# A change to a kernel

A Trainium2 kernel in raw Bass. Each change is traced through the code before it is run; then its result is given, and at the end why.

## The inputs

From the reference program:

~~~python
D_MODEL = 1024
BATCH = 1
SEQ = 512
DEPTH = 2
CHUNK = 64
EPS = 1e-6
HEAD_DIM = 64
A_HEADS = 8
A_KV_HEADS = 2
A_WINDOW = 128
A_WIN_CHUNKS = A_WINDOW // CHUNK
A_WIDTH = A_HEADS * HEAD_DIM
N_BUCKETS = 32
MAX_DISTANCE = 128
R_HEADS = 4
R_QK_DIM = 64
R_V_DIM = 128
R_WIDTH = R_HEADS * R_V_DIM
S_HEADS = 8
S_HEAD_DIM = 64
S_D_INNER = S_HEADS * S_HEAD_DIM
S_STATE = 64
S_GROUPS = 2
S_CONV = 4
S_XBC = S_D_INNER + 2 * S_GROUPS * S_STATE
D_MIX = A_WIDTH + R_WIDTH + S_D_INNER
IN_SPLITS = (A_HEADS * HEAD_DIM, A_KV_HEADS * HEAD_DIM, A_KV_HEADS * HEAD_DIM,
             R_HEADS * R_QK_DIM, R_HEADS * R_QK_DIM, R_WIDTH, R_WIDTH,
             S_D_INNER, S_XBC, S_HEADS)
D_IN = sum(IN_SPLITS)
FFN_DIM = 2816
FFN_CONV = 3
kernel_name = 'hybrid_swa_retention_ssd_convffn'
_drawn_inputs = setup_inputs
def setup_inputs(seed: int = 0) -> dict:
    key = jax.random.key(seed)
    ks = jax.random.split(key, 20)
    f32 = jnp.float32
    def nrm(k, shape, s):
        return jax.random.normal(k, shape, f32) * s
    x = nrm(ks[0], (BATCH, SEQ, D_MODEL), 1.0)
    w_in = nrm(ks[1], (DEPTH, D_MODEL, D_IN), D_MODEL ** -0.5)
    w_out = nrm(ks[2], (DEPTH, D_MIX, D_MODEL), D_MIX ** -0.5)
    norm_mix_g = 1.0 + nrm(ks[3], (DEPTH, D_MODEL), 0.02)
    norm_ffn_g = 1.0 + nrm(ks[4], (DEPTH, D_MODEL), 0.02)
    final_norm_g = 1.0 + nrm(ks[5], (D_MODEL,), 0.02)
    rel_bias = nrm(ks[6], (N_BUCKETS, A_HEADS), 0.5)
    attn_sinks = nrm(ks[7], (DEPTH, A_HEADS), 0.5)
    ret_gn_g = 1.0 + nrm(ks[8], (DEPTH, R_WIDTH), 0.02)
    ssm_conv_w = nrm(ks[9], (DEPTH, S_CONV, S_XBC), S_CONV ** -0.5)
    ssm_conv_b = nrm(ks[10], (DEPTH, S_XBC), 0.01)
    dt0 = jnp.exp(jax.random.uniform(ks[11], (DEPTH, S_HEADS), f32, math.log(1e-3), math.log(1e-1)))
    ssm_dt_bias = dt0 + jnp.log(-jnp.expm1(-dt0))
    ssm_A_log = jnp.log(jax.random.uniform(ks[12], (DEPTH, S_HEADS), f32, 1.0, 16.0))
    ssm_D = 1.0 + nrm(ks[13], (DEPTH, S_HEADS), 0.1)
    ssm_norm_g = 1.0 + nrm(ks[14], (DEPTH, S_D_INNER), 0.02)
    ffn_w_up = nrm(ks[15], (DEPTH, D_MODEL, 2 * FFN_DIM), D_MODEL ** -0.5)
    ffn_conv_w = nrm(ks[16], (DEPTH, FFN_CONV, FFN_DIM), FFN_CONV ** -0.5)
    ffn_conv_b = nrm(ks[17], (DEPTH, FFN_DIM), 0.01)
    ffn_w_down = nrm(ks[18], (DEPTH, FFN_DIM, D_MODEL), FFN_DIM ** -0.5)
    return {'x': x, 'w_in': w_in, 'w_out': w_out, 'norm_mix_g': norm_mix_g,
            'norm_ffn_g': norm_ffn_g, 'final_norm_g': final_norm_g, 'rel_bias': rel_bias,
            'attn_sinks': attn_sinks, 'ret_gn_g': ret_gn_g, 'ssm_conv_w': ssm_conv_w,
            'ssm_conv_b': ssm_conv_b, 'ssm_dt_bias': ssm_dt_bias, 'ssm_A_log': ssm_A_log,
            'ssm_D': ssm_D, 'ssm_norm_g': ssm_norm_g, 'ffn_w_up': ffn_w_up,
            'ffn_conv_w': ffn_conv_w, 'ffn_conv_b': ffn_conv_b, 'ffn_w_down': ffn_w_down}
def setup_inputs(seed=0):
    import zlib
    import numpy as np
    out = dict(_drawn_inputs(seed))
    spreads = {}
    factors = {'norm_ffn_g': 2.763,
     'final_norm_g': 19.777,
     'attn_sinks': 184.208,
     'ret_gn_g': 5.254,
     'ssm_conv_b': 5.392,
     'ssm_norm_g': 3.806,
     'ffn_conv_b': 8.0,
     'rel_bias': 2.868}
    for name, (base, spread) in spreads.items():
        noise = np.random.default_rng([zlib.crc32(name.encode()), seed]).standard_normal(out[name].shape)
        drawn = base * np.exp(spread * noise) if base else spread * noise
        out[name] = __import__('jax').numpy.asarray(drawn.astype(out[name].dtype))
    for name, factor in factors.items():
        out[name] = (out[name] * factor).astype(out[name].dtype)
    return out
~~~

## The kernel

This version passes the check below. Parts that the changes do not touch are left out, as marked.

~~~python
import math
import concourse.bass as bass
from concourse import mybir
from contextlib import ExitStack
DEPTH = 2
D, S, P = 1024, 512, 128
KD = D // P
FFN = 2816
FT = FFN // P
HALVES = ((0, 12), (12, 10))
BLK = 128
NB = S // BLK
CH = 64
NCH = S // CH
EPS = 1e-6
NEG = -1e30
TINY = 1e-30
SLOTS = 4
POOL_SQUARES = 2
U_CONV, U_K, U_V, U_Q, U_RK, U_RQ, U_RV = (0, 1, 2, 3, 5, 7), 4, 6, 8, 12, 14, 16
GROUP = 4
U_Z, U_RG = (20, 21, 22, 23), (24, 25, 26, 27)
N_IN = 28
U_OUT = N_IN
U_UP = [U_OUT + 24, 0]
U_DN = [U_UP[0] + 2 * HALVES[0][1], 0]
U_UP[1] = U_DN[0] + 8
U_DN[1] = U_UP[1] + 2 * HALVES[1][1]
N_UNITS = U_DN[1] + 8
N_EV = N_UNITS - 2
def unit_tiles():
    return [8] * N_IN + [4] * 24 + [8] * 24 + [12] * 8 + [8] * 20 + [10] * 8
def segments():
    units, unit_end = [None] * GROUP, [5, 6, 7, 11]
    pack_end = {0: 1, 1: 2, 2: 3, 3: 4, 4: 8, 5: 9, 6: 10, 7: 11}
    at, n = GROUP * KD, 11
    for tiles in unit_tiles()[GROUP:]:
        runs, k = [], 0
        while k < tiles:
            m = min(4 - at % 4, tiles - k)
            n += 1
# ... lines 42 to 47 left out
SEGS, UNIT_END, PACK_END, N_SEGS = segments()
N_PACKS = len(PACK_END)
SEG0 = 5
SCHEDULE = (
# ... lines 52 to 57 left out
def step_of(name):
    head = name.rstrip("0123456789")
    return head, int(name[len(head):]) if len(name) > len(head) else 0
BANKS = {
# ... lines 62 to 65 left out
def bank_uses():
    count, number = [0] * 6, {}
    for name in SCHEDULE + ["FNORM"]:
        head, idx = step_of(name)
        banks = (5,) if name == "FNORM" else BANKS.get(head, ())
        for i, b in enumerate(banks):
            if idx == NB - 1 and (head, b) in (("SB", 1), ("RB", 5)):
                continue
            number[(name, i)] = count[b]
            count[b] += 1
    return number, count
BANK_USE, BANK_TOTAL = bank_uses()
ACT_LINKS = 5
DVE_LINKS = 82
KB = 256
OFF = {}
def lay(name, at, size):
    OFF[name] = (at, at + size)
    return at + size
_a = lay("xs", 0, 8 * KB)
_a = lay("bc", _a, 4 * KB)
_a = lay("xdt", _a, 2 * KB)
_a = lay("xdec", _a, 2 * KB)
_a = lay("lm", _a, 8 * KB)
_a = lay("cs", _a, 4 * KB)
_a = lay("hst", _a, 2 * KB)
_a = lay("btok", _a, S)
_a = lay("cbm", _a, 2 * S)
_a = lay("dts", _a, S)
_a = lay("crows", _a, 2 * P)
_a = lay("aq", _a, 8 * KB)
_a = lay("ak", _a, CH + S)
_a = lay("av", _a, CH + S)
_a = lay("vwin", _a, 4 * P)
_a = lay("lg", _a, 4 * KB)
_a = lay("pt", _a, 4 * KB)
_a = lay("rk", _a, 4 * KB)
_a = lay("rq", _a, 4 * KB)
ARENA = _a
lay("relh", 0, 8 + 191)
lay("relt", KB, 191)
lay("vtok", OFF["xdec"][0], 8 * KB)
lay("kd", OFF["xdt"][0], KB)
lay("qd", OFF["xdt"][0] + KB, KB)
lay("rpt", OFF["bc"][0], 2 * KB)
lay("rst", OFF["bc"][0] + 2 * KB, KB)
lay("ry", OFF["aq"][0], 8 * KB)
lay("sg", OFF["xs"][0], 8 * KB)
lay("fpad", 0, 2 + S)
lay("fy", 1024, S)
lay("fs", 1536, S)
lay("fb", 2048, S)
lay("fg", 2560, S)
assert OFF["vtok"][1] <= OFF["hst"][0]
def build(nc, a, out):
    f32, f32r = mybir.dt.float32, mybir.dt.float32r
    ALU, ACT, AX = mybir.AluOpType, mybir.ActivationFunctionType, mybir.AxisListType
    with ExitStack() as ctx:
        def sb(name, shape, dt=f32):
            return ctx.enter_context(nc.sbuf_tensor(name, shape, dt))
        def sem(name):
            return ctx.enter_context(nc.semaphore(name))
# ... lines 128 to 130 left out
        w_raw = sb("w_raw", [P, SLOTS, 512])
        w_hi, w_lo = sb("w_hi", [P, SLOTS, 512], f32r), sb("w_lo", [P, SLOTS, 512], f32r)
        wdt_raw = sb("wdt_raw", [P, DEPTH * 64])
        wdt_g = sb("wdt_g", [P, KD, 32])
        arena = sb("arena", [P, ARENA])
        rstd, ssq = sb("rstd", [P, S]), sb("ssq", [P, S])
        sq = sb("sq", [P, 2, S])
# ... lines 138 to 150 left out
        scratch = nc.dram_tensor("rel_scratch", (8, 64 * 192), f32, kind="Internal").ap()
        cum_rows = nc.dram_tensor("cum_rows", (8, S), f32, kind="Internal").ap()
        exp_rows = nc.dram_tensor("exp_rows", (8, S), f32, kind="Internal").ap()
        def ar(name, *dims):
            lo, hi = OFF[name]
            v = arena[:, lo:hi]
            if len(dims) == 1:
                return v.rearrange("p (a b) -> p a b", a=dims[0])
            if len(dims) == 2:
                return v.rearrange("p (a b c) -> p a b c", a=dims[0], b=dims[1])
            return v
        xs = ar("xs", 4)
        bcT = ar("bc", 2)
        xdt, xdec = ar("xdt"), ar("xdec")
        lms = arena[:, OFF["lm"][0]:OFF["lm"][1]].rearrange("p (b g j s) -> p b g j s", b=2, g=2, j=4)
        css = ar("cs", 2, 4)
        hst, btok, cbm = ar("hst", 2), ar("btok"), ar("cbm", 2, NB)
        dts, crows = ar("dts"), ar("crows", 2)
        aq = ar("aq", NCH)
        ak, av = ar("ak"), ar("av")
        vwin = ar("vwin", 2, 2)
        lg = ar("lg")
        pt = ar("pt", 2)
        rk, rq = ar("rk", 2), ar("rq", 2)
        vtok = ar("vtok", NB, 4)
        kd, qd, rpt, rst = ar("kd"), ar("qd", 2), ar("rpt", 4), ar("rst", 2)
        ry, sg = ar("ry", 4), ar("sg", 4)
        fpad, fy, fs, fb, fg = (ar(n) for n in ("fpad", "fy", "fs", "fb", "fg"))
        relw, relh = ar("relh")[0:32, 0:8], ar("relh")[0:32, 8:]
        relt = ar("relt")[0:8, :]
        yt = arena[:, 0:KD * S].rearrange("p (o s) -> p o s", o=KD)
        dense = [ctx.enter_context(nc.psum_tensor(f"dense{i}", [P, 512], f32)) for i in range(2)]
        M = [ctx.enter_context(nc.psum_tensor(f"mix{i}", [P, 512], f32)) for i in range(6)]
        raw_loaded = [sem(f"raw_loaded{i}") for i in range(SLOTS)]
        hi_ready, lo_ready = sem("w_hi_ready"), sem("w_lo_ready")
        run_done = sem("run_done")
        evac, group_evac = sem("unit_evacuated"), sem("group_unit_evacuated")
        m_ready = [sem(f"mix{i}_ready") for i in range(6)]
        m_free = [sem(f"mix{i}_free") for i in range(6)]
        x_loaded, c_loaded = [sem(f"x_loaded{o}") for o in range(KD)], sem("consts_loaded")
        p_loaded, rel_loaded = sem("params_loaded"), sem("rel_loaded")
        rows_done, cum_written = sem("rows_done"), sem("cum_written")
        bc_loaded = [sem(f"bc_loaded{i}") for i in range(2)]
        ec_loaded = [sem(f"ec_loaded{i}") for i in range(2)]
        h_hi_ready, h_lo_ready = sem("h_hi_ready"), sem("h_lo_ready")
        sq_ready, ssq_added, rstd_ready = sem("sq_ready"), sem("ssq_added"), sem("rstd_ready")
        pool_sq_ready = sem("pool_sq_ready")
        dchain, achain = sem("vector_chain"), sem("scalar_chain")
        wdt_ready, dts_done, dt_in = sem("wdt_ready"), sem("dts_done"), sem("dt_in")
        conv_summed, conv_done = sem("conv_summed"), sem("conv_done")
        dt_exp, dt_one, dt_ln, dt_done = sem("dt_exp"), sem("dt_one"), sem("dt_ln"), sem("dt_done")
        wdec_in, wdec_exp, cdec_done = sem("wdec_in"), sem("wdec_exp"), sem("cdec_done")
# ... lines 203 to 206 left out
        grs, gn_done, s_hi, s_lo = sem("group_rs"), sem("group_normed"), sem("ssd_hi"), sem("ssd_lo")
        lg_in, lg_exp, p_done = sem("lg_in"), sem("lg_exp"), sem("p_done")
        a_hi, a_lo = sem("att_hi"), sem("att_lo")
        rot_done = sem("rot_done")
        qd_done, y_sum = sem("qd_done"), sem("ssd_y_summed")
        g_silu, r_sq, r_rs, rn_done = sem("g_silu"), sem("r_sq"), sem("r_rs"), sem("rn_done")
        r_hi, r_lo = sem("ret_hi"), sem("ret_lo")
        f_scaled, f_conv, f_silu = sem("f_scaled"), sem("f_conv"), sem("f_silu")
        f_prod, f_hi, f_lo = sem("f_prod"), sem("f_hi"), sem("f_lo")
        relt_mm, relt_ready, rel_written = sem("relt_mm"), sem("relt_ready"), sem("rel_written")
        bias_loaded, setup_done = sem("bias_loaded"), sem("setup_done")
        y_ready, stored = sem("y_ready"), sem("stored")
        block = ctx.enter_context(nc.Block())
        def bank(b, parts):
            return M[b][:, :].rearrange("p (a c) -> p a c", a=parts)
        def ready(name, i, l):
            return l * BANK_TOTAL[BANKS_OF(name)[i]] + BANK_USE[(name, i)] + 1
        @block.sync
        def _(sp):
            sp.dma_start(p_all[:, :], a["params"]).then_inc(p_loaded, 16)
            sp.dma_start(ar("relh")[0:32, :], a["rel"]).then_inc(rel_loaded, 16)
            for o in range(KD):
                sp.dma_start(x[:, o, :], a["xT"][o]).then_inc(x_loaded[o], 16)
                if o < SLOTS:
                    sp.dma_start(w_raw[:, o, :], a["w"][o]).then_inc(raw_loaded[o], 16)
            sp.dma_start(wdt_raw[:, :], a["wdt"]).then_inc(c_loaded, 16)
            sp.dma_start(c_all[:, :], a["consts"]).then_inc(c_loaded, 16)
            sp.wait_ge(relt_ready, 1)
            sp.dma_start(scratch.rearrange("h (q r) -> h q r", r=192)[:, :, 0:191],
                         relt.unsqueeze(1).broadcast_to([8, CH, 191])).then_inc(rel_written, 16)
            def biases():
                sp.wait_ge(rel_written, 16)
                for h in range(8):
                    t, hh = h // 2, h % 2
                    shear = scratch[h:h + 1, 63:63 + CH * 191].rearrange("o (q r) -> (o q) r", r=191)
                    sp.dma_start(bias[64 * hh:64 * hh + 64, t, :], shear[:, 0:P]).then_inc(bias_loaded, 16)
            for l in range(DEPTH):
                def weights(g0, g1):
                    with sp.Fori(g0, g1) as i:
                        for s in range(SLOTS):
                            sp.wait_ge(lo_ready, i * SLOTS + (l * N_PACKS + SLOTS + s + 1))
                            sp.dma_start(w_raw[:, s, :], a["w"][i * SLOTS + (l * N_PACKS + SLOTS + s)])\
                                .then_inc(raw_loaded[s], 16)
                def spread(n):
                    c = slice(BLK * n, BLK * n + BLK)
                    sp.dma_start(lms[:, n % 2].rearrange("p g j s -> p (g j) s"),
                                 cum_rows[:, c].unsqueeze(0).broadcast_to([P, 8, BLK])).then_inc(bc_loaded[n % 2], 16)
                    if n:
                        for g in range(2):
                            sp.dma_start(css[64 * g:64 * g + 64, n % 2],
                                         exp_rows[4 * g:4 * g + 4, c].unsqueeze(0).broadcast_to([64, 4, BLK]))\
                                .then_inc(ec_loaded[n % 2], 16)
                weights(0, 1)
                if l == 0:
                    biases()
                weights(1, 5)
                sp.wait_ge(rows_done, l + 1)
                sp.wait_ge(m_free[5], ready("CM", 1, l) + 1)
                for i, rows in enumerate((cum_rows, exp_rows)):
                    for b in range(NB):
                        sp.dma_start(rows[:, BLK * b:BLK * b + BLK], crows[32 * b:32 * b + 8, i, :])\
                            .then_inc(cum_written, 16)
                sp.wait_ge(cum_written, (l + 1) * (16 * 2 * NB))
                spread(0)
                spread(1)
                weights(5, 7)
                sp.wait_ge(m_ready[4], ready("SB0", 1, l))
                sp.wait_ge(m_ready[5], ready("SB0", 2, l))
                spread(2)
                weights(7, 8)
                sp.wait_ge(m_ready[4], ready("SB1", 1, l))
                sp.wait_ge(m_ready[5], ready("SB1", 2, l))
                spread(3)
                weights(8, N_PACKS // SLOTS)
            for o in range(KD):
                sp.wait_ge(y_ready, o + 1)
                sp.dma_start(out[o], yt[:, o, :]).then_inc(stored, 16)
            sp.wait_ge(stored, 16 * KD)
        @block.gpsimd
        def _(pool):
            nc.gpsimd.memset(tok[:, :], 0.0).then_inc(lo_ready, SLOTS)
            for o in range(POOL_SQUARES):
                pool.wait_ge(x_loaded[o], 16)
                nc.gpsimd.tensor_tensor(ssq[:, :] if o == 0 else sq[:, o % 2, :], x[:, o, :], x[:, o, :],
                                        ALU.mult).then_inc(pool_sq_ready, 1)
            with pool.Fori(0, DEPTH * N_PACKS // SLOTS + 1) as i:
                for s in range(SLOTS):
                    pool.wait_ge(hi_ready, i * SLOTS + s + 1)
                    nc.gpsimd.tensor_tensor(w_lo[:, s, :], w_raw[:, s, :], w_hi[:, s, :].bitcast(f32),
                                            ALU.subtract).then_inc(lo_ready, 1)
        @block.scalar
        def _(act):
            links = [0]
            base = [0]
            def link(ins):
                links[0] += 1
                ins.then_inc(achain, 1)
                act.wait_ge(achain, base[0] + links[0])
            def high_tile(e, o):
                nc.scalar.activation(h_hi[:, o, :], x[:, o, :], ACT.Copy,
                                     scale=gcol(e, o)).then_inc(h_hi_ready, 1)
            def square_tile(e, o):
                if o >= 3:
                    act.wait_ge(ssq_added, e * 7 + o - 2)
                dst = ssq[:, :] if o == 0 else sq[:, o % 2, :]
                nc.scalar.activation(dst, x[:, o, :], ACT.Square).then_inc(sq_ready, 1)
            def norm_tile(e, o, l_evac):
                act.wait_ge(evac, l_evac)
                high_tile(e, o)
                square_tile(e, o)
            def rms(e, name, l):
                act.wait_ge(m_ready[5], ready(name, 0, l))
                nc.scalar.activation(rstd[:, :], M[5][:, :], ACT.Ln, scale=1.0 / D,
                                     bias=par["eps"][:, 0:1]).then_inc(m_free[5], 1)
                act.wait_ge(m_free[5], ready(name, 0, l) + 1)
                nc.scalar.activation(rstd[:, :], rstd[:, :], ACT.Exp, scale=-0.5).then_inc(rstd_ready, 1)
            def gcol(e, o):
                return par["g"][:, bass.ds(e * KD + o, 1)]
            nc.scalar.preload_act_table(ACT.Exp)
            act.wait_ge(p_loaded, 16)
            for o in range(KD):
                act.wait_ge(x_loaded[o], 16)
                high_tile(0, o)
                if o < SLOTS:
                    act.wait_ge(raw_loaded[o], 16)
                    nc.scalar.activation(w_hi[:, o, :], w_raw[:, o, :], ACT.Copy).then_inc(hi_ready, 1)
                if o > POOL_SQUARES:
                    square_tile(0, o - 1)
            square_tile(0, KD - 1)
            act.wait_ge(c_loaded, 16 * N_CONST_LOADS)
            with act.Fori(0, DEPTH) as l:
                base[0] = l * ACT_LINKS
                links[0] = 0
                packs = [SLOTS]
                def hi_pack(slot, group, free):
                    act.wait_ge(raw_loaded[slot], (l * (N_PACKS // SLOTS) + group + 1) * 16)
                    act.wait_ge(run_done, l * N_SEGS + (SEG0 + free))
                    nc.scalar.activation(w_hi[:, slot, :], w_raw[:, slot, :], ACT.Copy).then_inc(hi_ready, 1)
                def hi_to(last):
                    while packs[0] <= last:
                        p = packs[0]
                        hi_pack(p % SLOTS, p // SLOTS, PACK_END[p - SLOTS])
                        packs[0] += 1
                def conv_silu(n):
                    t = U_CONV.index(n)
                    dst = bcT[:, t, :] if t < 2 else xs[:, t - 2, :]
                    act.wait_ge(conv_summed, l * 6 + t + 1)
                    nc.scalar.activation(dst, dst, ACT.Silu).then_inc(conv_done, 1)
                def split_from(dst, src, done):
                    nc.scalar.activation(dst, src, ACT.Copy).then_inc(done, 1)
                for name in SCHEDULE:
                    step, n = step_of(name)
# ... lines 359 to 368 left out
                    elif step == "D":
# ... lines 370 to 376 left out
                        elif n in U_Z:
# ... lines 378 to 382 left out
                            if t >= 2:
                                act.wait_ge(m_ready[4], ready("SN0", 0, l))
                            nc.scalar.activation(sq[:, t % 2, :], xs[:, t, :], ACT.Square).then_inc(z_sq, 1)
                        elif n in U_RG:
                            t = U_RG.index(n)
# ... lines 388 to 401 left out
                    elif step == "CM":
                        act.wait_ge(m_ready[5], ready(name, 1, l))
                        nc.scalar.activation(crows[:, 0, :], M[5][:, 0:P], ACT.Copy).then_inc(rows_done, 1)
                        nc.scalar.activation(crows[:, 1, :], M[5][:, 0:P], ACT.Exp).then_inc(m_free[5], 1)
                    elif step == "TOL":
# ... lines 407 to 413 left out
                    elif step == "BC":
                        act.wait_ge(m_ready[0], ready(name, 0, l))
                        nc.scalar.activation(btok, M[0][:, :], ACT.Copy).then_inc(m_free[0], 1)
                    elif step == "SA":
                        for g in range(2):
# ... lines 419 to 431 left out
                    elif step == "AS":
                        act.wait_ge(m_ready[4], ready(name, 2, l))
                        nc.scalar.activation(vwin[:, n % 2, :, :], M[4][:, 0:2 * P].rearrange(
                            "p (c d) -> p c d", c=2), ACT.Copy).then_inc(m_free[4], 1)
                        act.wait_ge(lg_in, l * 4 + n + 1)
                        link(nc.scalar.activation(sk[:, :], sk[:, :], ACT.Exp))
                        nc.scalar.activation(lg, lg, ACT.Exp).then_inc(lg_exp, 1)
                    elif step == "AT":
                        for c in range(2):
                            act.wait_ge(m_ready[2 + c], ready(name, c, l))
                            nc.scalar.activation(pt[:, c, :], M[2 + c][:, :], ACT.Copy).then_inc(m_free[2 + c], 1)
                    elif step == "AV":
                        act.wait_ge(m_ready[2], ready(name, 0, l))
# ... lines 445 to 447 left out
                    elif step == "RV":
                        act.wait_ge(m_ready[5], ready(name, 0, l))
                        nc.scalar.activation(vtok[:, :, n, :], bank(5, 4), ACT.Copy).then_inc(m_free[5], 1)
                    elif step == "RB":
                        for j in range(2):
                            act.wait_ge(m_ready[3 + j], ready(name, j, l))
                            dst = ar("ry", 2, 2)[:, :, j, BLK * n:BLK * n + BLK]
                            nc.scalar.activation(dst, M[3 + j][:, 0:2 * P].rearrange("p (t s) -> p t s", t=2),
                                                 ACT.Copy).then_inc(m_free[3 + j], 1)
                    elif step == "RN":
                        if n == 0:
                            act.wait_ge(m_free[4], ready("RB3", 1, l) + 1)
                            for j in range(2):
                                nc.scalar.activation(sq[:, j, :], ry[:, j, :], ACT.Square).then_inc(r_sq, 1)
                        for j in range(2):
                            act.wait_ge(m_ready[j], ready(name, j, l))
# ... lines 464 to 469 left out
                        if n == 0:
                            for j in range(2):
                                nc.scalar.activation(sq[:, j, :], ry[:, 2 + j, :], ACT.Square).then_inc(r_sq, 1)
                    elif step == "RX":
                        act.wait_ge(rn_done, l * 4 + n + 1)
# ... lines 475 to 506 left out
        def _(dve):
            V = nc.vector
            links = [0]
            base = [0]
            def link(ins):
                links[0] += 1
                ins.then_inc(dchain, 1)
                dve.wait_ge(dchain, base[0] + links[0])
            def gcol(e, o):
                return par["g"][:, bass.ds(e * KD + o, 1)]
            for i in range(6):
                V.memset(rstd[:, i:i + 1], 0.0).then_inc(m_free[i], 1)
            V.memset(rstd[:, 6:7], 0.0).then_inc(evac, 2)
            V.memset(rstd[:, 7:8], 0.0).then_inc(sq_ready, POOL_SQUARES)
            for i in range(2):
                link(V.memset(pad[:, i, 0:3], 0.0))
            link(V.memset(wdt_g[:, :, :], 0.0))
            dve.wait_ge(relt_mm, 1)
            V.tensor_copy(relt, dense[0][0:8, 0:191]).then_inc(relt_ready, 1)
            dve.wait_ge(p_loaded, 16)
            def low_tile(e, o):
                dve.wait_ge(h_hi_ready, e * 8 + o + 1)
                V.scalar_tensor_tensor(h_lo[:, o, :], x[:, o, :], gcol(e, o), h_hi[:, o, :].bitcast(f32),
                                       ALU.mult, ALU.subtract).then_inc(h_lo_ready, 1)
            def sum_tile(e, o):
                dve.wait_ge(sq_ready, e * 8 + o + 1)
                if o > 1:
                    dve.wait_ge(ssq_added, e * 7 + o - 1)
                V.tensor_tensor(ssq[:, :], ssq[:, :], sq[:, o % 2, :], ALU.add).then_inc(ssq_added, 1)
            def norm_tile(e, o):
                low_tile(e, o)
                if o:
                    sum_tile(e, o)
            for o in range(KD):
                low_tile(0, o)
                if o == POOL_SQUARES:
                    dve.wait_ge(pool_sq_ready, POOL_SQUARES)
                if o > 1:
                    sum_tile(0, o - 1)
            sum_tile(0, KD - 1)
            dve.wait_ge(c_loaded, 16 * N_CONST_LOADS)
            with dve.Fori(0, DEPTH) as l:
                base[0] = l * DVE_LINKS
                links[0] = 3
                def lo_from(dst, src, hi, done):
                    V.tensor_tensor(dst, src, hi.bitcast(f32), ALU.subtract).then_inc(done, 1)
                def conv(n):
                    t = U_CONV.index(n)
                    dst = bcT[:, t, :] if t < 2 else xs[:, t - 2, :]
                    taps = par["sconv"]
                    link(V.tensor_scalar(dst, pad[:, n % 2, 3:3 + S], taps[:, bass.ds(l * 30 + t * 5 + 3, 1)],
                                         taps[:, bass.ds(l * 30 + t * 5 + 4, 1)], ALU.mult, ALU.add))
                    for k in (2, 1, 0):
                        ins = V.scalar_tensor_tensor(
                            dst, pad[:, n % 2, k:k + S], taps[:, bass.ds(l * 30 + t * 5 + k, 1)],
                            dst, ALU.mult, ALU.add)
                        if k:
                            link(ins)
                    ins.then_inc(conv_summed, 1)
                V.memset(ak[:, 0:CH], 0.0)
                V.memset(av[:, 0:CH], 0.0)
                V.tensor_tensor(wdt_g[:, :, 0:8],
                                wdt_raw[:, bass.ds(l * 64, 64)].rearrange("p (k h) -> p k h", h=8),
                                par["g"][:, bass.ds(l * 2 * KD, KD)].unsqueeze(2).broadcast_to([P, KD, 8]),
                                ALU.mult).then_inc(wdt_ready, 1)
                for name in SCHEDULE:
# ... lines 573 to 585 left out
                    elif step == "D":
# ... lines 587 to 604 left out
                        if n >= N_IN:
                            o = (n - N_IN) % 8
                            V.tensor_tensor(x[:, o, :], d[:, :], x[:, o, :], ALU.add).then_inc(evac, 1)
                            if n > N_IN + 16:
                                norm_tile(l * 2 + 1, o - 1)
# ... lines 610 to 627 left out
                    elif step == "TK":
                        dve.wait_ge(m_ready[4], ready(name, 0, l))
                        V.tensor_tensor(dt_v[:, :].rearrange("p (b h) -> p b h", h=8),
                                        M[4][:, 0:32].rearrange("p (b h) -> p b h", h=8),
                                        par["dtb"][:, bass.ds(l * 8, 8)].unsqueeze(1).broadcast_to([P, NB, 8]),
                                        ALU.add).then_inc(m_free[4], 1)
                        dve.wait_ge(m_free[4], ready(name, 0, l) + 1)
                        V.tensor_scalar(dt_a[:, :], dt_v[:, :], 0.0, None, ALU.max).then_inc(dt_in, 1)
                    elif step == "DTB":
                        dve.wait_ge(dt_exp, l + 1)
                        V.tensor_scalar(dt_u[:, :], dt_e[:, :], 1.0, None, ALU.add).then_inc(dt_one, 1)
                        link(V.tensor_scalar(dt_w[:, :], dt_e[:, :], 1.0, -1.0, ALU.add, ALU.add))
                        link(V.tensor_scalar(dt_w[:, :], dt_w[:, :], TINY, None, ALU.add))
# ... lines 641 to 650 left out
                    elif step == "CM":
# ... lines 652 to 654 left out
                        dve.wait_ge(m_free[4], ready(name, 0, l) + 1)
                        V.tensor_tensor(wdec[:, :], lastb[:, :], tok[:, 32:64], ALU.subtract).then_inc(wdec_in, 1)
                    elif step == "TOL":
                        dve.wait_ge(wdec_exp, l + 1)
                        link(V.tensor_tensor(wdec[:, :], wdec[:, :], tok[:, 0:32], ALU.mult))
                        for g in range(2):
                            dve.wait_ge(m_ready[2 + g], ready("BC", 1 + g, l))
                            V.tensor_tensor(cbm[:, g], bank(2 + g, NB), consts["causal"][:, :].unsqueeze(1)
                                            .broadcast_to([P, NB, P]), ALU.mult).then_inc(m_free[2 + g], 1)
                    elif step == "SA":
                        def heads(t, at):
                            return t[:, at:at + 8].unsqueeze(2).broadcast_to([P, 8, 64])
# ... lines 667 to 678 left out
                        if n:
                            dve.wait_ge(ec_loaded[n % 2], l * (64 if n % 2 else 32) + (64 if n == 3 else 32))
                            cs = css[:, n % 2]
                            V.tensor_tensor(cs, cs, bcT[:, 1, BLK * n:BLK * n + BLK].unsqueeze(1)
                                            .broadcast_to([P, 4, P]), ALU.mult).then_inc(cs_done, 1)
                        for g in range(2):
                            dve.wait_ge(l_exp, l * 8 + 2 * n + g + 1)
# ... lines 686 to 689 left out
                    elif step == "SB":
                        last = n == NB - 1
                        if not last:
# ... lines 693 to 696 left out
                            else:
                                dve.wait_ge(cdec_done, l * 2 + 2)
                                link(V.tensor_tensor(new.rearrange("p (j d) -> p j d", j=4),
                                                     hst[:, n % 2, :].rearrange("p (j d) -> p j d", j=4),
                                                     cdec[:, n, :].unsqueeze(2).broadcast_to([P, 4, 64]),
                                                     ALU.mult))
                                V.tensor_tensor(new, new, M[1][:, 0:256], ALU.add).then_inc(m_free[1], 1)
                        for g in range(2):
                            dve.wait_ge(m_ready[4 + g], ready(name, 1 + g, l))
                            for j in range(2):
                                t = 2 * g + j
                                c = xs[:, t, BLK * n:BLK * n + BLK]
                                ins = V.scalar_tensor_tensor(c, c, dvec[:, bass.ds(l, 1), t],
                                                             M[4 + g][:, P * j:P * j + P], ALU.mult, ALU.add)
                                ins.then_inc(y_sum if j == 0 else m_free[4 + g], 1)
                    elif step == "SX":
                        dve.wait_ge(grs, l * 2 + n + 1)
# ... lines 714 to 720 left out
                    elif step == "AS":
# ... lines 722 to 725 left out
                        for g in range(2):
                            dve.wait_ge(m_ready[g], ready(name, g, l))
                            b2 = bias[:, 2 * g:2 * g + 2, :].rearrange("p m k -> p (m k)")
                            V.scalar_tensor_tensor(
                                lg[:, 512 * g:512 * g + 512].rearrange("p (c k) -> p c k", c=2),
                                bank(g, 2), 64.0 ** -0.5, b2.unsqueeze(1).broadcast_to([P, 2, 256]),
                                ALU.mult, ALU.add).then_inc(m_free[g], 1)
                        dve.wait_ge(m_free[0], ready(name, 0, l) + 1)
                        dve.wait_ge(m_free[1], ready(name, 1, l) + 1)
# ... lines 735 to 744 left out
                        V.tensor_tensor(l3, l3, mx[:, :].unsqueeze(2).broadcast_to([P, 8, P]),
                                        ALU.subtract).then_inc(lg_in, 1)
                    elif step == "AX":
                        l3 = lg.rearrange("p (r k) -> p r k", k=P)
# ... lines 749 to 754 left out
                    elif step == "AV":
                        for c in range(2):
# ... lines 757 to 761 left out
                            V.tensor_tensor(m_lo[:, 4:8, at:at + CH], src,
                                            m_hi[:, 4:8, at:at + CH].bitcast(f32), ALU.subtract)\
                                .then_inc(m_free[2] if c else a_lo, 1)
                    elif step == "RP":
                        r = (rk if n < 2 else rq)[:, n % 2, :]
# ... lines 767 to 774 left out
                        dve.wait_ge(m_free[4], ready(name, 0, l) + 1)
                        V.tensor_tensor(r, r, rot[:, :], ALU.add).then_inc(rot_done, 1)
                    elif step == "RA":
                        dve.wait_ge(m_ready[0], ready(name, 0, l))
# ... lines 779 to 816 left out
                for half, (g0, ng) in enumerate(HALVES):
                    k0 = links[0]
                    e0 = UNIT_END[U_UP[half] - 1]
                    with dve.Fori(0, ng) as i:
# ... lines 821 to 831 left out
                        V.scalar_tensor_tensor(fy, fpad[:, 0:S], par["fconv"][:, bass.ds(fi * 4, 1)],
                                               fy, ALU.mult, ALU.add).then_inc(f_conv, 1)
                        dve.wait_ge(run_done, l * N_SEGS + (SEG0 + e0 + 4) + i * 4)
                        V.tensor_tensor(fb, dense[1][:, :], rstd[:, :], ALU.mult).then_inc(evac, 1)
# ... lines 836 to 840 left out
                        V.tensor_tensor(m_lo[:, bass.ds(i, 1), :], fg.unsqueeze(1),
                                        m_hi[:, bass.ds(i, 1), :].bitcast(f32), ALU.subtract).then_inc(f_lo, 1)
                    links[0] = k0 + ng
                    for n in range(U_DN[half], U_DN[half] + 8):
                        o = n - U_DN[half]
                        dve.wait_ge(run_done, l * N_SEGS + (SEG0 + UNIT_END[n]))
                        V.tensor_tensor(x[:, o, :], dense[n % 2][:, :], x[:, o, :], ALU.add).then_inc(evac, 1)
                        if half == 1 and o:
                            norm_tile(l * 2 + 2, o - 1)
                norm_tile(l * 2 + 2, KD - 1)
                assert links[0] == 3 + DVE_LINKS, links
            dve.wait_ge(rstd_ready, 2 * DEPTH + 1)
            for o in range(KD):
                V.scalar_tensor_tensor(yt[:, o, :], x[:, o, :], par["g"][:, 2 * DEPTH * KD + o:2 * DEPTH * KD + o + 1],
                                       rstd[:, :], ALU.mult, ALU.mult).then_inc(y_ready, 1)
        @block.tensor
        def _(pe):
            T = nc.tensor
            def mm(dst, lhsT, rhs, start=True, stop=True):
                return T.matmul(dst, lhsT, rhs, start=start, stop=stop)
            pe.wait_ge(rel_loaded, 16)
            mm(dense[0][0:8, 0:191], relw, relh).then_inc(relt_mm, 1)
            mm(dense[1][0:8, 0:8], relw, relw).then_inc(run_done, SEG0)
            pe.wait_ge(relt_ready, 1)
            def unit(bankno, number, runs, src_hi, src_lo, wait_for_tile=None):
                pe.wait_ge(evac, number + 1)
                d = dense[bankno][:, :]
                last = runs[-1][3] + runs[-1][4] - 1
                for slot, pack, t0, k0, m in runs:
                    pe.wait_ge(hi_ready, pack + 1)
                    for j in range(m):
                        w = w_hi[:, slot, P * (t0 + j):P * (t0 + j) + P]
# ... lines 873 to 876 left out
                        mm(d, w, src_lo(k), start=False, stop=False)
                    pe.wait_ge(lo_ready, pack + 1 + SLOTS)
                    for j in range(m):
                        k = k0 + j
# ... lines 881 to 883 left out
            def h_tile(event):
                def wait(k):
                    pe.wait_ge(h_hi_ready, event * 8 + k + 1)
                    pe.wait_ge(h_lo_ready, event * 8 + k + 1)
                return wait
            h_src = (lambda k: h_hi[:, k, :], lambda k: h_lo[:, k, :])
            def m_src(t0):
                return (lambda k: m_hi[:, t0 + k, :], lambda k: m_lo[:, t0 + k, :])
            def norm(e, name, l):
                pe.wait_ge(c_loaded, 16 * N_CONST_LOADS)
                pe.wait_ge(ssq_added, e * 7 + 7)
                take(name, 0, l)
                mm(M[5][:, :], ones[:, :], ssq[:, :]).then_inc(m_ready[5], 1)
            def take(name, i, l):
                pe.wait_ge(m_free[BANKS_OF(name)[i]], ready(name, i, l))
            with pe.Fori(0, DEPTH) as l:
                def dense_unit(n, src, wait_for_tile=None):
                    runs = [(p % SLOTS, l * N_PACKS + p, t0, k0, m) for p, t0, k0, m in SEGS[n]]
                    unit(n % 2, l * N_EV + n - 2, runs, *src, wait_for_tile)
                group_banks = (dense[0], dense[1], M[2], M[3])
                def group_mm(u, k, low, start=False, stop=False):
                    w = (w_lo if low else w_hi)[:, k % SLOTS, P * u:P * u + P]
                    d = group_banks[u][:, :]
                    ins = mm(d, w, h_hi[:, k, :], start, stop)
                    return ins if low else mm(d, w, h_lo[:, k, :], False, False)
                def group_pack(k):
                    h_tile(l * 2)(k)
                    pe.wait_ge(hi_ready, l * N_PACKS + k + 1)
                    for u in range(GROUP):
                        if k == 0 and u < 2:
# ... lines 914 to 916 left out
                        group_mm(u, k, False, start=k == 0)
                    pe.wait_ge(lo_ready, l * N_PACKS + k + 1 + SLOTS)
                    for u in range(GROUP):
                        ins = group_mm(u, k, True)
                    ins.then_inc(run_done, 1)
                def group_unit(u):
                    for k in range(SLOTS, KD):
                        h_tile(l * 2)(k)
                        pe.wait_ge(hi_ready, l * N_PACKS + k + 1)
                        group_mm(u, k, False)
                        if u == GROUP - 1:
                            group_mm(u, k, True, stop=k == KD - 1).then_inc(run_done, 1)
                    if u < GROUP - 1:
                        for k in range(SLOTS, KD):
                            pe.wait_ge(lo_ready, l * N_PACKS + k + 1 + SLOTS)
                            ins = group_mm(u, k, True, stop=k == KD - 1)
                        ins.then_inc(run_done, 1)
                def ret_tile(k):
                    pe.wait_ge(r_lo, l * 4 + k + 1)
                for name in SCHEDULE:
# ... lines 937 to 1030 left out
                    elif step == "SN":
                        pe.wait_ge(z_sq, l * 4 + 2 * n + 2)
                        take(name, 0, l)
                        mm(M[4][:, :], ones[:, :], sq[:, 0, :], True, False)
                        mm(M[4][:, :], ones[:, :], sq[:, 1, :], False, True).then_inc(m_ready[4], 1)
                    elif step == "AS":
                        pe.wait_ge(evac, l * N_EV + U_RK)
# ... lines 1038 to 1126 left out
                    elif step == "RN":
                        for j in range(2):
                            pe.wait_ge(r_sq, l * 4 + 2 * n + j + 1)
                            take(name, j, l)
                            mm(M[j][:, :], ones[:, :], sq[:, j, :]).then_inc(m_ready[j], 1)
                for half, (g0, ng) in enumerate(HALVES):
                    p0 = SEGS[U_UP[half]][0][0]
                    def up(u, i):
                        runs = [(2 * u + s, l * N_PACKS + (p0 + 2 * u + s) + i * 4, 0, 4 * s, 4) for s in range(2)]
                        unit(u, l * N_EV + (U_UP[half] - 2 + u) + i * 2, runs, *h_src,
                             h_tile(l * 2 + 1) if half == 0 and u == 0 else None)
                    def g_tile(k):
                        if k in (0, ng - 1):
                            pe.wait_ge(f_lo, l * FT + (g0 + ng - 1 + (k > 0)))
# ... lines 1141 to 1152 left out
CONSTS = {"ident": P, "ones": P, "center": P, "perm": P, "sel": 8, "causal": P, "cos": S, "sin": S,
          "decin": 4 * P, "qdec": 2 * P, "kdec": 4, "gch": 2}
PARAMS = {"g": (2 * DEPTH + 1) * KD, "sconv": DEPTH * 30, "sng": DEPTH * 4, "gng": DEPTH * 4,
          "fconv": DEPTH * FT * 4, "D": DEPTH * 4, "sinks": DEPTH * 4, "dtb": DEPTH * 8, "alog": DEPTH * 8, "eps": 1}
N_CONST_LOADS = 2
def pieces(tile, widths):
    at, views = 0, {}
    for n, w in widths.items():
        views[n] = tile[:, at:at + w]
        at += w
    return views
def BANKS_OF(name):
    if name == "FNORM":
        return BANKS["NORM"]
    head, _ = step_of(name)
    return BANKS[head]
def constants():
# ... lines 1170 to 1183 left out
    c["cos"] = np.tile(np.cos(ang.astype(np.float64)), (4, 1)).astype(f)
    c["sin"] = np.tile(np.sin(ang.astype(np.float64)), (4, 1)).astype(f)
# ... lines 1186 to 1218 left out
    def unit(w, out_cols):
        tiles.extend(w[P * k:P * k + P][:, out_cols] for k in range(w.shape[0] // P))
# ... lines 1221 to 1235 left out
    tiles.extend(np.zeros((P, P), np.float32) for _ in range(4 * SLOTS))
    t = np.stack(tiles).reshape(-1, 4, P, P)
    return np.ascontiguousarray(t.transpose(0, 2, 1, 3)).reshape(-1, P, 512)
def lay_out(i):
    import numpy as np
    def arr(n):
        return np.asarray(i[n])
    def by_feature(v):
        return np.ascontiguousarray(v.reshape(v.shape[0], -1, P).transpose(2, 0, 1)).reshape(P, -1)
# ... lines 1245 to 1263 left out
    for n, v in (("dtb", "ssm_dt_bias"), ("alog", "ssm_A_log")):
        p[n] = np.tile(arr(v).reshape(1, -1), (P, 1))
# ... lines 1266 to 1268 left out
def kernel(**inputs):
# ... lines 1270 to 1275 left out
    a = {n: nc.dram_tensor("in_" + n, v.shape, f32, kind="ExternalInput").ap() for n, v in arrays.items()}
    out = nc.dram_tensor("out_y", (KD, P, S), f32, kind="ExternalOutput").ap()
# ... lines 1278 to 1282 left out
~~~

## The check

Each version is built for the chip and then run in the instruction-level simulator with its race detector on. The run must end, and the outputs must be finite and agree with the reference within bounds. A version can fail by a data race, a semaphore race, a deadlock, NaN or inf, wrong values, a read of memory that it has not written, or a refusal by the build. The simulator fills memory that was never written with NaN and refuses most reads of bytes that still belong to an earlier tile.

## Change 1, to the kernel above

~~~diff
--- before.py
+++ after.py
@@ -17,6 +17,7 @@
 TINY = 1e-30
 SLOTS = 4
 POOL_SQUARES = 2
+FIRST_LOADS = "x0 w0 x1 x2 x3 w1 x4 x5 w2 x6 x7 w3".split()
 U_CONV, U_K, U_V, U_Q, U_RK, U_RQ, U_RV = (0, 1, 2, 3, 5, 7), 4, 6, 8, 12, 14, 16
 GROUP = 4
 U_Z, U_RG = (20, 21, 22, 23), (24, 25, 26, 27)
@@ -178,6 +179,7 @@
         fpad, fy, fs, fb, fg = (ar(n) for n in ("fpad", "fy", "fs", "fb", "fg"))
         relw, relh = ar("relh")[0:32, 0:8], ar("relh")[0:32, 8:]
         relt = ar("relt")[0:8, :]
+        sq0 = arena[:, 4 * KB:4 * KB + KD * S].rearrange("p (o s) -> p o s", o=KD)
         yt = arena[:, 0:KD * S].rearrange("p (o s) -> p o s", o=KD)
         dense = [ctx.enter_context(nc.psum_tensor(f"dense{i}", [P, 512], f32)) for i in range(2)]
         M = [ctx.enter_context(nc.psum_tensor(f"mix{i}", [P, 512], f32)) for i in range(6)]
@@ -225,15 +227,18 @@
         def _(sp):
             sp.dma_start(p_all[:, :], a["params"]).then_inc(p_loaded, 16)
             sp.dma_start(ar("relh")[0:32, :], a["rel"]).then_inc(rel_loaded, 16)
-            for o in range(KD):
-                sp.dma_start(x[:, o, :], a["xT"][o]).then_inc(x_loaded[o], 16)
-                if o < SLOTS:
-                    sp.dma_start(w_raw[:, o, :], a["w"][o]).then_inc(raw_loaded[o], 16)
+            for name in FIRST_LOADS:
+                i = int(name[1:])
+                if name[0] == "x":
+                    sp.dma_start(x[:, i, :], a["xT"][i]).then_inc(x_loaded[i], 16)
+                else:
+                    sp.dma_start(w_raw[:, i, :], a["w"][i]).then_inc(raw_loaded[i], 16)
             sp.dma_start(wdt_raw[:, :], a["wdt"]).then_inc(c_loaded, 16)
             sp.dma_start(c_all[:, :], a["consts"]).then_inc(c_loaded, 16)
-            sp.wait_ge(relt_ready, 1)
-            sp.dma_start(scratch.rearrange("h (q r) -> h q r", r=192)[:, :, 0:191],
-                         relt.unsqueeze(1).broadcast_to([8, CH, 191])).then_inc(rel_written, 16)
+            def spread_bias():
+                sp.wait_ge(relt_ready, 1)
+                sp.dma_start(scratch.rearrange("h (q r) -> h q r", r=192)[:, :, 0:191],
+                             relt.unsqueeze(1).broadcast_to([8, CH, 191])).then_inc(rel_written, 16)
             def biases():
                 sp.wait_ge(rel_written, 16)
                 for h in range(8):
@@ -258,8 +263,11 @@
                                 .then_inc(ec_loaded[n % 2], 16)
                 weights(0, 1)
                 if l == 0:
+                    spread_bias()
+                weights(1, 2)
+                if l == 0:
                     biases()
-                weights(1, 5)
+                weights(2, 5)
                 sp.wait_ge(rows_done, l + 1)
                 sp.wait_ge(m_free[5], ready("CM", 1, l) + 1)
                 for i, rows in enumerate((cum_rows, exp_rows)):
@@ -285,15 +293,20 @@
         @block.gpsimd
         def _(pool):
             nc.gpsimd.memset(tok[:, :], 0.0).then_inc(lo_ready, SLOTS)
+            def low(s, pack):
+                pool.wait_ge(hi_ready, pack + 1)
+                nc.gpsimd.tensor_tensor(w_lo[:, s, :], w_raw[:, s, :], w_hi[:, s, :].bitcast(f32),
+                                        ALU.subtract).then_inc(lo_ready, 1)
             for o in range(POOL_SQUARES):
                 pool.wait_ge(x_loaded[o], 16)
                 nc.gpsimd.tensor_tensor(ssq[:, :] if o == 0 else sq[:, o % 2, :], x[:, o, :], x[:, o, :],
                                         ALU.mult).then_inc(pool_sq_ready, 1)
-            with pool.Fori(0, DEPTH * N_PACKS // SLOTS + 1) as i:
+                low(o, o)
+            for s in range(POOL_SQUARES, SLOTS):
+                low(s, s)
+            with pool.Fori(1, DEPTH * N_PACKS // SLOTS + 1) as i:
                 for s in range(SLOTS):
-                    pool.wait_ge(hi_ready, i * SLOTS + s + 1)
-                    nc.gpsimd.tensor_tensor(w_lo[:, s, :], w_raw[:, s, :], w_hi[:, s, :].bitcast(f32),
-                                            ALU.subtract).then_inc(lo_ready, 1)
+                    low(s, i * SLOTS + s)
         @block.scalar
         def _(act):
             links = [0]
@@ -324,15 +337,18 @@
                 return par["g"][:, bass.ds(e * KD + o, 1)]
             nc.scalar.preload_act_table(ACT.Exp)
             act.wait_ge(p_loaded, 16)
-            for o in range(KD):
-                act.wait_ge(x_loaded[o], 16)
-                high_tile(0, o)
-                if o < SLOTS:
-                    act.wait_ge(raw_loaded[o], 16)
-                    nc.scalar.activation(w_hi[:, o, :], w_raw[:, o, :], ACT.Copy).then_inc(hi_ready, 1)
-                if o > POOL_SQUARES:
-                    square_tile(0, o - 1)
-            square_tile(0, KD - 1)
+            def first_square(o):
+                nc.scalar.activation(sq0[:, o, :], x[:, o, :], ACT.Square).then_inc(sq_ready, 1)
+            for name in FIRST_LOADS:
+                i = int(name[1:])
+                if name[0] == "x":
+                    act.wait_ge(x_loaded[i], 16)
+                    high_tile(0, i)
+                else:
+                    act.wait_ge(raw_loaded[i], 16)
+                    nc.scalar.activation(w_hi[:, i, :], w_raw[:, i, :], ACT.Copy).then_inc(hi_ready, 1)
+                if i >= POOL_SQUARES and name[0] == "x":
+                    first_square(i)
             act.wait_ge(c_loaded, 16 * N_CONST_LOADS)
             with act.Fori(0, DEPTH) as l:
                 base[0] = l * ACT_LINKS
@@ -537,13 +553,20 @@
                 low_tile(e, o)
                 if o:
                     sum_tile(e, o)
+            def first_sum(o):
+                if o < POOL_SQUARES:
+                    dve.wait_ge(pool_sq_ready, o + 1)
+                dve.wait_ge(sq_ready, o + 1)
+                if o > 1:
+                    dve.wait_ge(ssq_added, o - 1)
+                src = sq[:, o % 2, :] if o < POOL_SQUARES else sq0[:, o, :]
+                V.tensor_tensor(ssq[:, :], ssq[:, :], src, ALU.add).then_inc(ssq_added, 1)
             for o in range(KD):
                 low_tile(0, o)
-                if o == POOL_SQUARES:
-                    dve.wait_ge(pool_sq_ready, POOL_SQUARES)
-                if o > 1:
-                    sum_tile(0, o - 1)
-            sum_tile(0, KD - 1)
+                if o > 2:
+                    first_sum(o - 2)
+            first_sum(KD - 2)
+            first_sum(KD - 1)
             dve.wait_ge(c_loaded, 16 * N_CONST_LOADS)
             with dve.Fori(0, DEPTH) as l:
                 base[0] = l * DVE_LINKS
~~~

### Trace

1. Hunks in order.
   - Constant `FIRST_LOADS`: six-way interleave of x0..x7 and w0..w3.
   - `sq0`: view of `arena`, floats 1024 to 5120, as [P, 8, 512].
   - SP: first loads follow `FIRST_LOADS`. The `scratch` store moves into `spread_bias()`, after `weights(0, 1)`. `biases()` moves behind a new `weights(1, 2)`, and `weights(2, 5)` follows.
   - Pool: `low(s, pack)`; packs 0 to 3 are peeled off and interleaved with the two squares, and the loop starts at 1.
   - ACT: start-up order follows `FIRST_LOADS`; squares 2..7 go to `sq0` without the `ssq_added` wait.
   - DVE: `first_sum` replaces `sum_tile(0, ·)` and lags by two tiles.

2. Load order. In `FIRST_LOADS` the x names run 0..7 and the w names 0..3, each exactly once. `x_loaded[i]` and `raw_loaded[i]` are per tile, so each gets 16 from one DMA. ACT increments `h_hi_ready` in x order and `hi_ready` in w order, so `h_hi_ready >= o + 1` and `hi_ready >= pack + 1` still name the right tile. Totals are 8 and 4, as before.

3. Pool by hand. The memset gives `lo_ready` 4. Then come square 0, `low(0, 0)` waiting `hi_ready >= 1`, square 1, `low(1, 1)` waiting 2, and lows 2 and 3 waiting 3 and 4. `lo_ready` reaches 8. The loop's first trip i=1 waits 5..8, and its last trip is i = DEPTH*N_PACKS//SLOTS, the old last. Could Pool and ACT now block each other? ACT's start-up loop waits only on DMA semaphores, so `hi_ready` comes without Pool. DVE's wait on `pool_sq_ready` 2 needs only the params, x0, w0 and x1 loads and ACT's w0 copy. There is no cycle.

4. ACT squares. The condition `i >= POOL_SQUARES and name[0] == "x"` gives i = 2..7, six increments of `sq_ready`. With DVE's `then_inc(sq_ready, POOL_SQUARES)` the total is 8, so event 1's base `e * 8` still fits. Each square has its own 512 floats, so dropping the `ssq_added` wait loses no protection of a two-slot ring.

5. DVE sums. Trips o=3..7 call `first_sum(1)` to `first_sum(5)`, then 6 and 7: seven sums, `ssq_added` 7, which `e * 7 + 7` in `norm` expects.
   - `first_sum(1)` waits `pool_sq_ready >= 2`, covering both `ssq` and `sq[:, 1]`.
   - `first_sum(2)` waits `sq_ready >= 3` (2 from DVE plus square 2) and `ssq_added >= 1`.
   - `first_sum(7)` waits 8 and 6. It reads `sq0[:, 7]`, written by the sixth ACT square.
   Every read-modify-write of `ssq` waits for the previous one to complete.

6. Is `sq_ready` now a semaphore race? DVE's +2 and ACT's +1s come from two engines, and ACT no longer follows `ssq_added` between them. Could three ACT increments satisfy `>= 3` without DVE's +2? The waiter is DVE itself, whose memset lies before the `link` waits on `dchain`. The Trainium skill describes the VectorE queue as strict FIFO. The +2 is therefore in before any of these waits, so value o+1 always requires ACT's first o-1 squares, which ACT makes in FIFO order. The earlier code also left ACT's first square unordered against the +2, so the kind of overlap is not new. The wait has one meaning.

7. Placement of `sq0`. With KB = 256: xs 0..2048, bc ..3072, xdt ..3584, xdec ..4096, lm ..6144. Used tiles 2..7 occupy 2048..5120, inside bc, xdt, xdec and lm. Does it hit start-up data? `relh` is 0..199 and `relt` 256..447, both below 2048. `ak` and `av`, which DVE memsets at the loop start, begin at 12032. `crows` ends at 9984. None overlaps.

8. Later writers of 2048..5120.
   - `conv` writes `bcT`, over tiles 2 and 3 of `sq0`, on DVE, which has waited `ssq_added >= 6` before its last sum.
   - `conv_silu` follows `conv_summed` from DVE.
   - `lms` starts at 4096, tiles 6 and 7, and is written by DMA in `spread(0)`. SP first waits `rows_done` and `m_free[5]` for CM. Those come from ACT after `m_ready[5]`; ACT's `rms` waits the norm matmul, which waited `ssq_added >= 7`. All reads of `sq0` are complete by then.
   - ACT's later writes of `vtok` come in the schedule, with `rms` in the chain; the exact place of NORM in `SCHEDULE` is left out.

9. Removed ACT waits on `ssq_added`: did they order anything else? They tied ACT to DVE's initial memsets of `rstd`. ACT first writes `rstd` in `rms`, after `m_ready[5]`, which needs `ssq_added` 7 and hence those memsets. Closed.

10. The moved `relt` store. `weights(0, 1)` waits `lo_ready` 5..8, supplied by step 3 without DVE's schedule. Then `relt_ready` is met by the PE matmul and DVE copy, neither of which needs SP beyond the `rel` DMA. `weights(1, 2)` waits 9..12, the lows of packs 4..7. Their `hi_pack` waits use PACK_END 1..4, which are the four `group_pack` increments. `group_pack` needs h tiles, packs 0..3 and free banks; part of it is left out. Nothing printed there needs `bias_loaded`, so delaying `biases()` past it creates no printed cycle.

11. Does the later store let something overwrite `relt` (256..447, inside xs tile 0) first? `conv(2)` writes that tile. Before the change SP issued the store without waiting for it before `weights(0, 1)`, and units 0..3 need only packs 0..7, so SP's own `rel_written` wait could not order `conv(2)`. The order has to come from a wait on the store in the left-out consumer lines, and a wait on `rel_written` is equally valid for a later issue. Such a wait cannot deadlock, because the store depends on nothing DVE does in its schedule. The deciding line is not visible.

12. Shear reads. `biases()` still waits `rel_written >= 16` before reading `scratch`, and `bias_loaded` still totals 128. `l` is a Python integer on SP, so both guarded calls are emitted once.

13. Weighing. No certain fault emerges. The riskiest new access is the ACT square into `sq0` over bc, xdt, xdec and lm; it is closed by `pe.wait_ge(ssq_added, e * 7 + 7)` and the chain to `rows_done`. The remaining doubt is the unseen guard between the `relt` store and xs tile 0, and the two-engine `sq_ready`. The forecast is a pass.

Verdict before the run: it passes the check (chance of passing: 83 in 100).

### Result

The version failed with a data race.

~~~text
RaceCondition: Single-core race (core 0)
WRITE(arena) without proper synchronization with prior op READ(arena) that updates rel_written to 16, but this WRITE only waited on rel_written >= 0. The prior op is SDMA packets on HWDGE queue of SP (qSPDynamicHW) engines 0,1,2,3,4,5,6,7 (#20 on engine 0).
Prior Instruction I-84 :  SP DMACopy wait:S[relt_ready]>=1 out=[dt.float32@rel_scratch_set:[[192, 512], [1, 1], [1, 191]]] in=[dt.float32@arena_set+256:[[17792, 8], [0, 64], [1, 191]]] queue=qSPDynamicHW mode=Copy oob_is_err=True cce_op=AluOpType.bypass single_packet=False ant_dge_precooked=False  update:S[rel_written]+=16
Current Instruction I-2286 : DVE TensorScalarPtr out=[dt.float32@arena_set:[[17792, 128], [1, 512]]] in=[dt.float32@pad_set+3:[[1032, 128], [1, 512]], dt.float32@params_set:R[DVE_tmp_2291][[341, 128], [1, 1]], dt.float32@params_set:R[DVE_tmp_2297][[341, 128], [1, 1]]] op0=AluOpType.mult reverse0=False op1=AluOpType.add reverse1=False apply_transpose=False is_tensor_scalar_addr=False is_scalar_tensor_tensor=False is_tensor_tensor_scan=False negate_second_output=False  update:S[vector_chain]++1
~~~

## Trying a fix

The store I-84 reads `relt`, `arena` floats 256 to 446, and raises `rel_written` by 16. I-2286, DVE's first tap of `conv(2)`, writes `xs` tile 0, floats 0 to 511, having waited on `rel_written` for nothing. Step 11 assumed an unseen wait. Previously the store preceded the loads of packs 4 to 7 on the SP queue; within a ring a later write follows an earlier read, so `raw_loaded` for those packs, which units 0 to 3 need, also covered the store's read. Calling `spread_bias()` after `weights(0, 1)` removes that order. DVE therefore has to wait for the store. One wait before its layer loop covers every later writer and leaves the store where the change put it. No other printed start-up access lost such cover.

~~~diff
--- before.py
+++ after.py
@@ -569,4 +569,5 @@
             first_sum(KD - 1)
             dve.wait_ge(c_loaded, 16 * N_CONST_LOADS)
+            dve.wait_ge(rel_written, 16)
             with dve.Fori(0, DEPTH) as l:
                 base[0] = l * DVE_LINKS
~~~

The full count of 16 means the store has read `relt` before `conv(2)` can write. It is incremented once, so the threshold stays valid. No cycle arises: SP reaches the store after `lo_ready` 8, which Pool and ACT supply without DVE's loop, and DVE has already raised `relt_ready`. What remains is a fault hidden behind this one, chiefly `sq_ready` with increments from two engines, or an unseen reader of `bias`. A pass is likely. Chance of passing: 84 in 100.

The patched version passed the check.

The run confirms that the store's read of `relt` now precedes DVE's layer loop and that the race is gone; the patched version was not run on a chip. The wait cures the fault and keeps every move of the change. It orders more than the fault needs: the `ak` and `av` memsets, `wdt_g` and any DVE step that the left-out `SCHEDULE` places before `conv(2)` are held as well. A wait at the head of `conv`, for `t == 2` only, would hold less; that variant was not run.

## Why change 1 failed

Within one ring a later packet's write comes after an earlier packet's read, and nothing orders one DMA engine against another. The store ran on engines 0 to 7. By the Trainium skill's rule for spreading a DMA, a 128-partition weight load uses all 16, so a full 16 on its `raw_loaded` covered each engine the store had used. That cover held only while the store stood ahead of the loads.

A chip could be harmed too: DVE may overwrite `relt` before the DMA reads it, and the bias table would be wrong.

The trace in hindsight. Step 11 went wrong. It found the right bytes and the right writer, then said the order "has to come from a wait on the store in the left-out consumer lines". No such wait was shown; it was inferred from the earlier kernel passing, and the run shows that `conv(2)` had none.

The step was right that SP's own `rel_written` wait could not order `conv(2)`, but wrong to conclude that the old position gave no order. The deciding lines were printed: `U_CONV` with `t - 2` gives unit 2 for xs tile 0, `weights(0, 1)` loads packs 4 to 7, and `raw_loaded` gates `hi_pack`, on which `group_unit` waits through `hi_ready`. The lines that carry unit 2 from its matmuls into `pad`, which `conv(2)` reads, are left out.

Step 13 then reduced this to a remaining doubt. Its other doubt, the two-engine `sq_ready`, did not fail in the patched version. Step 1's "six-way interleave" is also wrong: the list has twelve loads, eight x and four w.

To carry over. When a DMA is moved behind other DMAs on its queue, list the consumers that were ordered after it only through those DMAs' semaphores, and check who next writes its source bytes. A guard that is not printed must not be assumed from an earlier pass.
